# A change to a kernel

A Trainium2 kernel in Tile for eight cores. Each change is traced through the code before it is run; then its result is given, and at the end why.

## The inputs

From the reference program:

~~~python
D_MODEL = 1024
BATCH = 1
SEQ = 512
DEPTH = 1
RET_HEADS = 4
RET_HEAD_DIM = 128
RET_WIDTH = RET_HEADS * RET_HEAD_DIM
RET_CHUNK = 128
RET_ROPE_BASE = 10000.0
ATT_HEADS = 8
ATT_HEAD_DIM = 64
ATT_WIDTH = ATT_HEADS * ATT_HEAD_DIM
ATT_ROT_DIM = ATT_HEAD_DIM // 4
ATT_ROPE_BASE = 500000.0
MOBA_BLOCK = 256
MOBA_TOPK = 3
QUERY_BLOCK = 128
MIX_WIDTH = RET_WIDTH + ATT_WIDTH
IN_WIDTH = 4 * RET_WIDTH + 3 * ATT_WIDTH
FFN_DIM = 2816
NORM_EPS = 1e-6
kernel_name = "hybrid_retention_moba_macaron"
_drawn_inputs = setup_float32
def setup_float32(seed: int = 0) -> dict:
    key = jax.random.key(0)
    ks = jax.random.split(key, 16)
    L = DEPTH
    def w(k, shape, fan_in):
        return jax.random.normal(k, shape, jnp.float32) * fan_in ** -0.5
    def gain(k, shape):
        return 1.0 + 0.02 * jax.random.normal(k, shape, jnp.float32)
    return {
        "x": jax.random.normal(ks[0], (BATCH, SEQ, D_MODEL), jnp.float32),
        "ffn1_norm_w": gain(ks[1], (L, D_MODEL)),
        "ffn1_w_gate": w(ks[2], (L, D_MODEL, FFN_DIM), D_MODEL),
        "ffn1_w_up": w(ks[3], (L, D_MODEL, FFN_DIM), D_MODEL),
        "ffn1_w_down": w(ks[4], (L, FFN_DIM, D_MODEL), FFN_DIM),
        "mix_norm_w": gain(ks[5], (L, D_MODEL)),
        "w_in": w(ks[6], (L, D_MODEL, IN_WIDTH), D_MODEL),
        "ret_out_beta": gain(ks[7], (L, RET_WIDTH)),
        "q_norm_w": gain(ks[8], (L, ATT_HEAD_DIM)),
        "k_norm_w": gain(ks[9], (L, ATT_HEAD_DIM)),
        "att_out_beta": gain(ks[10], (L, ATT_WIDTH)),
        "w_out": w(ks[11], (L, MIX_WIDTH, D_MODEL), MIX_WIDTH),
        "ffn2_norm_w": gain(ks[12], (L, D_MODEL)),
        "ffn2_w_gate": w(ks[13], (L, D_MODEL, FFN_DIM), D_MODEL),
        "ffn2_w_up": w(ks[14], (L, D_MODEL, FFN_DIM), D_MODEL),
        "ffn2_w_down": w(ks[15], (L, FFN_DIM, D_MODEL), FFN_DIM),
    }
def setup_float32(seed=0):
    import zlib
    import numpy as np
    out = dict(_drawn_inputs(seed))
    spreads = {}
    factors = {'ffn1_norm_w': 4.677,
     'ret_out_beta': 8.0,
     'q_norm_w': 5.873,
     'k_norm_w': 5.07,
     'att_out_beta': 4.955,
     'ffn2_norm_w': 8.0}
    for name, (base, spread) in spreads.items():
        noise = np.random.default_rng([zlib.crc32(name.encode()), seed]).standard_normal(out[name].shape)
        drawn = base * np.exp(spread * noise) if base else spread * noise
        out[name] = __import__('jax').numpy.asarray(drawn.astype(out[name].dtype))
    for name, factor in factors.items():
        out[name] = (out[name] * factor).astype(out[name].dtype)
    return out
def setup_inputs():
    return {k: jnp.asarray(v).astype(jnp.bfloat16) for k, v in setup_float32(0).items()}
~~~

## The kernel

This version passes the check below. Lines that stand in the diff are not repeated here, as marked.

~~~python
import numpy as np
import ml_dtypes
import concourse.bass as bass
from concourse import mybir
# ... lines 5 to 19 stand in the diff
        "ffn1_w_up": (None, None, C8),
        "ffn1_w_down": (None, C8, None),
        "ffn2_w_gate": (None, None, C8),
        "ffn2_w_up": (None, None, C8),
        "ffn2_w_down": (None, C8, None),
        "ret_out_beta": (None, C8),
        "att_out_beta": (None, C8),
    }
def _consts():
    bf = ml_dtypes.bfloat16
    p = np.arange(128)
    ident = np.eye(128, dtype=np.float32)
    sel = (p[:, None] % 16 == np.arange(16)[None, :]).astype(np.float32)
    ones = np.full((128, 128), 1.0 / 1024, np.float32)
    cmask = np.where(p[None, :] <= p[:, None], 0.0, NEG).astype(np.float32)
    cb = np.concatenate([ident, sel, ones, cmask], axis=1).astype(bf)
    tok = np.arange(512, dtype=np.float64)
    inv = 10000.0 ** (-np.arange(64, dtype=np.float64) * 2.0 / 128)
    ang = tok[:, None] * inv[None, :]
    rt = np.concatenate([np.cos(ang), np.sin(ang)], axis=1)
    inv2 = 500000.0 ** (-np.arange(8, dtype=np.float64) * 2.0 / 16)
    ang2 = tok[:, None] * inv2[None, :]
    at = np.concatenate([np.cos(ang2), np.sin(ang2)], axis=1)
    tab = np.concatenate([rt, at], axis=1).astype(np.float32)
    tab = tab.reshape(4, 128, 144).transpose(1, 0, 2).copy()
    dec = np.zeros((4, 128, 512), np.float64)
    for h in range(4):
# ... lines 47 to 53 stand in the diff
    x = ins["x"][0]
    out = outs[0][0]
    cb_np, tab_np, dec_np, id_np = _consts()
    cb_d = nc.inline_tensor(cb_np, name="cbt")
    tab_d = nc.inline_tensor(tab_np, name="tabt")
    dec_d = nc.inline_tensor(dec_np, name="dect")
# ... lines 60 to 109 stand in the diff
            (256, 64, pid * 64 + 2048), (320, 64, pid * 64 + 2560),
            (384, 64, pid * 64 + 1024), (448, 64, (hd * 4 + 1 - pid) * 64 + 1024),
            (512, 64, pid * 64 + 1536), (576, 64, pid * 64 + 3072),
# ... lines 113 to 149 stand in the diff
                inc = cc.remote_dma_broadcast_einops(dst, src, remote_sem=sm, rearrange="R (S p) f -> S (R p) f")
                cc.wait_inc(sm, inc, acquire=[dst])
            def ag(dst, src, pat):
# ... lines 153 to 238 stand in the diff
            akT = one.tile([64, 512], FP, name="akT")
            vv = one.tile([128, 4, 128], FP, name="vv")
            av = one.tile([128, 4, 64], FP, name="av")
# ... lines 242 to 311 stand in the diff
                P.matmul(pa[:, 0:n], aqT[:, c], akT[:, 0:n], start=True, stop=False)
                P.matmul(pa[:, T * 128:n], ident, cmask, start=False, stop=True)
                pr = psum()
                for J in range(T + 1):
# ... lines 316 to 377 stand in the diff
                    V.scalar_tensor_tensor(out=f_[:, k * 512:(k + 1) * 512], in0=ps[0:16, :], scalar=32.0,
# ... lines 379 to 410 stand in the diff
~~~

## The check

Each version is built for the chip and then run in the instruction-level simulator with its race detector on. The run must end, and the outputs must be finite and agree with the reference within bounds. A version can fail by a data race, a semaphore race, a deadlock, NaN or inf, wrong values, a read of memory that it has not written, or a refusal by the build. The simulator fills memory that was never written with NaN and refuses most reads of bytes that still belong to an earlier tile. Tile gives a tile its slot at its first write; tiles of one tag take their slots in the order in which the code first writes them, while other ready work may be reordered; a deadlock over slots is found when the kernel is built.

## Change 1, to the kernel above

~~~diff
--- before.py
+++ after.py
@@ -5,15 +5,14 @@
 BF = mybir.dt.bfloat16
 FP = mybir.dt.float16
 F32 = mybir.dt.float32
-I32 = mybir.dt.int32
 ACT = mybir.ActivationFunctionType
 ALU = mybir.AluOpType
 AX = mybir.AxisListType
+ET = mybir.EngineType
 C8 = ("core_a", "core_b", "hbm")
 GROUPS = [list(range(8))]
 EPS = 1e-6
 NEG = -1e30
-FS = [(0, 128), (128, 128), (256, 96)]
 def input_shard_spec():
     return {
         "ffn1_w_gate": (None, None, C8),
@@ -47,7 +46,34 @@
         lg = np.log(1.0 - 2.0 ** (-5.0 - h))
         diff = np.arange(512)[None, :] - p[:, None]
         dec[h] = np.where(diff >= 0, np.exp(np.maximum(diff, 0) * lg), 0.0) * 128 ** -0.5
-    return cb, tab.reshape(128, 576), dec.astype(bf), ident
+    return cb, tab.reshape(128, 576), dec.astype(np.float32), ident
+class Plan:
+    def __init__(self):
+        self.u = {}
+    def add(self, name, emit, dur, deps=(), at=0.0):
+        self.u[name] = dict(emit=emit, dur=dur, deps=list(deps), at=at)
+    def order(self):
+        succ = {n: [] for n in self.u}
+        for n, d in self.u.items():
+            for m, lat in d["deps"]:
+                succ[m].append((n, lat))
+        tail = {}
+        for n in reversed(list(self.u)):
+            tail[n] = self.u[n]["dur"] + max([lat + tail[m] for m, lat in succ[n]], default=0.0)
+        done, t, left, seq = {}, 0.0, list(self.u), []
+        while left:
+            ready = {}
+            for n in left:
+                if all(m in done for m, _ in self.u[n]["deps"]):
+                    ready[n] = max([self.u[n]["at"]] + [done[m] + lat for m, lat in self.u[n]["deps"]])
+            first = min(ready.values())
+            t = max(t, first)
+            n = max((k for k in ready if ready[k] <= t + 0.1), key=lambda k: tail[k])
+            t = max(t, ready[n]) + self.u[n]["dur"]
+            done[n] = t
+            left.remove(n)
+            seq.append(n)
+        return seq, t
 def kernel(tc, ins, outs):
     nc = tc.nc
     V, S, P, G = nc.vector, nc.scalar, nc.tensor, nc.gpsimd
@@ -60,50 +86,57 @@
     id_d = nc.inline_tensor(id_np, name="idt")
     with (
         tc.sbuf_pool(name="one", bufs=1) as one,
-        tc.sbuf_pool(name="wk", bufs=2) as wk,
+        tc.sbuf_pool(name="wk", bufs=4) as wk,
         tc.psum_pool(name="ps", bufs=8) as psp,
     ):
         def psum():
             return psp.tile([128, 512], F32, name="bank")
-        def psum_bf(dt=FP):
+        def psum_h(dt=FP):
             return psp.tile([128, 1024], dt, name="bankb", tag="bank")
+        xt = [one.tile([128, 1024], BF, name=f"xt{t}") for t in range(4)]
+        cb = one.tile([128, 400], BF, name="cb")
+        ident, sel, ones, cmask = cb[:, 0:128], cb[:, 128:144], cb[:, 144:272], cb[:, 272:400]
+        w1 = [one.tile([128, 8, 384], BF, name=f"w1_{i}") for i in range(2)] + [one.tile([128, 3, 1024], BF, name="w1_2")]
+        w2 = [one.tile([128, 8, 384], BF, name=f"w2_{i}") for i in range(2)] + [one.tile([128, 3, 1024], BF, name="w2_2")]
+        vec = one.tile([25, 128], BF, name="vec")
+        eps = one.tile([128, 1], F32, name="eps")
+        xown = one.tile([64, 1024], BF, name="xown")
+        win = one.tile([128, 8, 640], BF, name="win")
+        tab = one.tile([128, 4, 144], F32, name="tab")
+        dec = one.tile([128, 512], F32, name="dec")
+        qkw = one.tile([128, 2, 64], BF, name="qkw")
+        idf = one.tile([128, 128], F32, name="idf")
+        wo = one.tile([128, 1024], BF, name="wo")
+        V.memset(eps[:], EPS)
+        for w in (w1, w2):
+            for i in range(2):
+                G.memset(w[i][:, :, 352:384], 0.0)
+            G.memset(w[2][96:128, 2, :], 0.0)
+        def load_gu(w, src):
+            r = src[0].rearrange("(t p) f -> p t f", p=128)
+            return [nc.sync.dma_start(out=w[:, q * 4:q * 4 + 4, 0:352], in_=r[:, q * 4:q * 4 + 4, :]) for q in range(2)]
+        def load_d(w, src):
+            return [nc.sync.dma_start(out=w[:, 0:2, :], in_=src[0][0:256, :].rearrange("(t p) f -> p t f", p=128)),
+                    nc.sync.dma_start(out=w[0:96, 2, :], in_=src[0][256:352, :])]
+        def load_x(t):
+            nc.sync.dma_start(out=xt[t][:], in_=x[t * 128:(t + 1) * 128, :])
+        load_x(0)
+        nc.sync.dma_start(out=cb[:], in_=cb_d[:, :])
+        nc.scalar.dma_start(out=vec[0:8, :], in_=ins["ffn1_norm_w"][0].rearrange("(a b) -> a b", b=128))
+        nc.scalar.dma_start(out=vec[8:16, :], in_=ins["mix_norm_w"][0].rearrange("(a b) -> a b", b=128))
+        nc.scalar.dma_start(out=vec[16:24, :], in_=ins["ffn2_norm_w"][0].rearrange("(a b) -> a b", b=128))
+        nc.scalar.dma_start(out=vec[24:25, 0:64], in_=ins["ret_out_beta"][:, :])
+        nc.scalar.dma_start(out=vec[24:25, 64:128], in_=ins["att_out_beta"][:, :])
+        load_gu(w1[0], ins["ffn1_w_gate"])
+        load_x(1)
+        load_gu(w1[1], ins["ffn1_w_up"])
+        load_x(2)
+        load_d(w1[2], ins["ffn1_w_down"])
+        load_x(3)
         pid = nc.sync.partition_id()
         hd = pid // 2
-        cb = one.tile([128, 400], BF, name="cb")
-        nc.sync.dma_start(out=cb[:], in_=cb_d[:, :])
-        ident, sel, ones, cmask = cb[:, 0:128], cb[:, 128:144], cb[:, 144:272], cb[:, 272:400]
-        identh = one.tile([128, 128], FP, name="identh")
-        V.tensor_copy(identh[:], ident)
-        xt = [one.tile([128, 1024], BF, name=f"xt{t}") for t in range(4)]
-        for t in range(2):
-            nc.sync.dma_start(out=xt[t][:], in_=x[t * 128:(t + 1) * 128, :])
-        vec = one.tile([25, 128], BF, name="vec")
-        for i, k in enumerate(["ffn1_norm_w", "mix_norm_w", "ffn2_norm_w"]):
-            nc.scalar.dma_start(out=vec[i * 8:(i + 1) * 8, :], in_=ins[k][0].rearrange("(a b) -> a b", b=128))
-        nc.scalar.dma_start(out=vec[24:25, 0:64], in_=ins["ret_out_beta"][:, :])
-        nc.scalar.dma_start(out=vec[24:25, 64:128], in_=ins["att_out_beta"][:, :])
-        wg1 = one.tile([128, 8, 352], BF, name="wg1")
-        wu1 = one.tile([128, 8, 352], BF, name="wu1")
-        wg2 = one.tile([128, 8, 352], BF, name="wg2")
-        wu2 = one.tile([128, 8, 352], BF, name="wu2")
-        wd1 = one.tile([128, 3, 1024], BF, name="wd1")
-        wd2 = one.tile([128, 3, 1024], BF, name="wd2")
-        def load_gu(w, src):
-            r = src[0].rearrange("(t p) f -> p t f", p=128)
-            for q in range(2):
-                nc.sync.dma_start(out=w[:, q * 4:q * 4 + 4, :], in_=r[:, q * 4:q * 4 + 4, :])
-        def load_d(w, src):
-            nc.sync.dma_start(out=w[:, 0:2, :], in_=src[0][0:256, :].rearrange("(t p) f -> p t f", p=128))
-            nc.sync.dma_start(out=w[0:96, 2, :], in_=src[0][256:352, :])
-        load_gu(wg1, ins["ffn1_w_gate"])
-        load_gu(wu1, ins["ffn1_w_up"])
-        for t in range(2, 4):
-            nc.sync.dma_start(out=xt[t][:], in_=x[t * 128:(t + 1) * 128, :])
-        load_d(wd1, ins["ffn1_w_down"])
-        xown = one.tile([64, 1024], BF, name="xown")
         for t in range(4):
             nc.sync.dma_start(out=xown[t * 16:(t + 1) * 16, :], in_=x[bass.ds(pid * 16 + t * 128, 16), :])
-        win = one.tile([128, 8, 640], BF, name="win")
         w_in = ins["w_in"][0].rearrange("(t p) f -> p t f", p=128)
         cols = [
             (0, 128, hd * 128), (128, 128, hd * 128 + 512),
@@ -113,37 +146,26 @@
         ]
         for o, n, src in cols:
             nc.sync.dma_start(out=win[:, :, o:o + n], in_=w_in[:, :, bass.ds(src, n)])
-        tab = one.tile([128, 4, 144], F32, name="tab")
         nc.sync.dma_start(out=tab[:].rearrange("p a b -> p (a b)"), in_=tab_d[:, :])
-        dec = one.tile([128, 512], BF, name="dec")
         nc.sync.dma_start(out=dec[:], in_=dec_d[bass.ds(hd, 1), :, :].rearrange("a p f -> (a p) f"))
-        qkw = one.tile([128, 2, 64], BF, name="qkw")
         nc.sync.dma_start(out=qkw[:, 0, :], in_=ins["q_norm_w"][:, :].partition_broadcast(128).rearrange("p a b -> p (a b)"))
         nc.sync.dma_start(out=qkw[:, 1, :], in_=ins["k_norm_w"][:, :].partition_broadcast(128).rearrange("p a b -> p (a b)"))
-        idf = one.tile([128, 128], F32, name="idf")
         nc.sync.dma_start(out=idf[:], in_=id_d[:, :])
-        wo = one.tile([128, 1024], BF, name="wo")
         w_out = ins["w_out"][0]
         nc.sync.dma_start(out=wo[0:64, :], in_=w_out[bass.ds(pid * 64, 64), :])
         nc.sync.dma_start(out=wo[64:128, :], in_=w_out[bass.ds(pid * 64 + 512, 64), :])
-        load_gu(wg2, ins["ffn2_w_gate"])
-        load_gu(wu2, ins["ffn2_w_up"])
-        load_d(wd2, ins["ffn2_w_down"])
+        late = load_gu(w2[0], ins["ffn2_w_gate"]) + load_gu(w2[1], ins["ffn2_w_up"]) + load_d(w2[2], ins["ffn2_w_down"])
+        def after(dma, inst):
+            tc.add_manual_dep(dma.ins, inst.ins.name, mybir.DependencyInfo(mybir.DependencyClass.Sync, mybir.DependencyReason.DATA),
+                              reason="later weights stay behind the first exchanges")
         rcv = [[one.tile([128, 1024], FP, name=f"rcv{s}_{t}") for t in range(4)] for s in range(3)]
-        agb = [[one.tile([128, 8, 256], FP, name=f"agb{s}_{h}") for h in range(2)] for s in range(2)]
+        agb = [[one.tile([128, 8, 128], FP, name=f"agb{s}_{t}") for t in range(4)] for s in range(2)]
         fin = [one.tile([128, 1024], BF, name=f"fin{t}") for t in range(4)]
         shared = [r[:] for s in rcv for r in s] + [a[:] for s in agb for a in s] + [f[:] for f in fin]
-        def rsqrt(v, shape, tg):
-            y = wk.tile(shape, F32, name="rs_y" + tg)
-            t_ = wk.tile(shape, F32, name="rs_t" + tg)
-            V.tensor_scalar(out=y[:].bitcast(I32), in0=v.bitcast(I32), scalar1=-0.5, scalar2=float(0x5F3759DF),
-                            op0=ALU.mult, op1=ALU.add)
-            for _ in range(3):
-                V.tensor_tensor(out=t_[:], in0=y[:], in1=y[:], op=ALU.mult)
-                V.scalar_tensor_tensor(out=t_[:], in0=t_[:], scalar=-0.5, in1=v, op0=ALU.mult, op1=ALU.mult)
-                V.scalar_tensor_tensor(out=y[:], in0=t_[:], scalar=1.5, in1=y[:], op0=ALU.add, op1=ALU.mult)
-            return y
-        with tc.collective(replica_groups=GROUPS, shared_outs=shared, sems=20) as cc:
+        with (
+            tc.collective(replica_groups=GROUPS, shared_outs=shared, sems=24) as cc,
+            tc.manual_schedule(engines={ET.PE, ET.DVE, ET.Activation, ET.Pool}),
+        ):
             sems = list(cc.sems)
             def a2a(dst, src):
                 sm = sems.pop()
@@ -153,86 +175,102 @@
                 sm = sems.pop()
                 inc = cc.remote_dma_broadcast_einops(dst, src, remote_sem=sm, repeat=pat)
                 cc.wait_inc(sm, inc, acquire=[dst])
+            def rsqrt(out_, v, scale, tg):
+                l_ = wk.tile([128, v.shape[1]], F32, name="ln" + tg)
+                S.activation(out=l_[:], in_=v, func=ACT.Ln, scale=scale, bias=eps[:])
+                S.activation(out=out_, in_=l_[:], func=ACT.Exp, scale=-0.5)
+            plan = Plan()
+            identh = one.tile([128, 128], FP, name="identh")
             wv = one.tile([128, 25], F32, name="wv")
-            pv = psum_bf(BF)
-            P.transpose(pv[:, 0:25], vec[:], ident[0:25, 0:25])
-            V.tensor_copy(wv[:], pv[:, 0:25])
-            xnT = [one.tile([128, 8, 256], FP, name=f"xnT{h}") for h in range(2)]
-            def prep(t):
-                junk = wk.tile([128, 1024], BF, name="junk")
+            wh = one.tile([128, 1], F32, name="wh")
+            xnT = [one.tile([128, 8, 128], FP, name=f"xnT{h}") for h in range(4)]
+            def u_wv():
+                pv = psum_h(BF)
+                P.transpose(pv[:, 0:25], vec[:], ident[0:25, 0:25])
+                V.tensor_copy(wv[:], pv[:, 0:25])
+                V.tensor_copy(identh[:], ident)
+            def u_prep(t):
+                junk = wk.tile([128, 1024], BF, name="junk", bufs=1)
                 v = wk.tile([128, 1], F32, name="v0")
                 S.activation(out=junk[:], in_=xt[t][:], func=ACT.Square, accum_out=v[:])
-                V.tensor_scalar(out=v[:], in0=v[:], scalar1=1.0 / 1024, scalar2=EPS, op0=ALU.mult, op1=ALU.add)
-                r = rsqrt(v[:], [128, 1], "1")
-                xn = wk.tile([128, 1024], FP, name="xn")
-                V.tensor_scalar(out=xn[:], in0=xt[t][:], scalar1=r[:], scalar2=None, op0=ALU.mult)
-                pt = psum_bf()
-                for dt in range(8):
-                    P.transpose(pt[:, dt * 128:(dt + 1) * 128], xn[:, dt * 128:(dt + 1) * 128], identh[:])
-                V.tensor_tensor(out=xnT[t // 2][:, :, (t % 2) * 128:(t % 2) * 128 + 128],
-                                in0=pt[:].rearrange("p (a b) -> p a b", a=8),
-                                in1=wv[:, 0:8].unsqueeze(2).to_broadcast([128, 8, 128]), op=ALU.mult)
-            xoT = [one.tile([128, 8, 32], F32, name=f"xoT{h}") for h in range(2)]
-            def prep_own():
-                pt = psum_bf(BF)
+                r = wk.tile([128, 1], F32, name="r0")
+                rsqrt(r[:], v[:], 1.0 / 1024, "0")
+                dg = wk.tile([128, 128], FP, name="dg")
+                V.tensor_scalar(out=dg[:], in0=ident, scalar1=r[:], scalar2=None, op0=ALU.mult)
+                for k in range(2):
+                    pt = psum()
+                    for d in range(4):
+                        dt = k * 4 + d
+                        P.matmul(pt[:, d * 128:(d + 1) * 128], xt[t][:, dt * 128:(dt + 1) * 128], dg[:], start=True, stop=True)
+                    V.tensor_tensor(out=xnT[t][:, k * 4:k * 4 + 4, :], in0=pt[:].rearrange("p (a b) -> p a b", a=4),
+                                    in1=wv[:, k * 4:k * 4 + 4].unsqueeze(2).to_broadcast([128, 4, 128]), op=ALU.mult)
+            xoT = one.tile([128, 8, 64], F32, name="xoT")
+            def u_own():
+                pt = psum_h(BF)
                 for dt in range(8):
                     P.transpose(pt[:, dt * 64:(dt + 1) * 64], xown[:, dt * 128:(dt + 1) * 128], ident[0:64, 0:64])
-                for h in range(2):
-                    V.tensor_copy(xoT[h][:], pt[:, 0:512].rearrange("p (a b) -> p a b", a=8)[:, :, h * 32:h * 32 + 32])
-            def ffn_half(s, h, rhs, wg, wu, wd):
-                hT = wk.tile([128, 3, 256], FP, name="hT")
-                for f, (fo, fs) in enumerate(FS):
-                    ps = psum()
+                S.copy(xoT[:].rearrange("p a b -> p (a b)"), pt[:, 0:512])
+            st = {}
+            def u_gate(s, T, rhs, w):
+                pg = psum()
+                for f in range(3):
                     for dt in range(8):
-                        P.matmul(ps[0:fs, 0:256], wg[:, dt, fo:fo + fs], rhs(dt), start=dt == 0, stop=dt == 7)
+                        P.matmul(pg[:, f * 128:(f + 1) * 128], w[0][:, dt, f * 128:(f + 1) * 128], rhs(dt), start=dt == 0, stop=dt == 7)
+                e = wk.tile([128, 384], F32, name="e")
+                S.activation(out=e[:], in_=pg[:, 0:384], func=ACT.Exp, scale=-1.0)
+                V.tensor_scalar(out=e[:], in0=e[:], scalar1=1.0, scalar2=None, op0=ALU.add)
+                V.reciprocal(e[:], e[:])
+                st[s, T] = pg, e
+            def u_up(s, T, rhs, w):
+                pg, e = st[s, T]
+                pu = psum()
+                for f in range(3):
                     for dt in range(8):
-                        P.matmul(ps[0:fs, 256:512], wu[:, dt, fo:fo + fs], rhs(dt), start=dt == 0, stop=dt == 7)
-                    sg = wk.tile([128, 256], F32, name="sg")
-                    S.activation(out=sg[0:fs, :], in_=ps[0:fs, 0:256], func=ACT.Silu)
-                    V.scalar_tensor_tensor(out=hT[0:fs, f, :], in0=ps[0:fs, 256:512], scalar=1.0 / 64, in1=sg[0:fs, :],
-                                           op0=ALU.mult, op1=ALU.mult)
-                for t in range(2):
-                    y = wk.tile([128, 1024], FP, name="y")
-                    for n in range(2):
-                        ps = psum()
-                        for f, (fo, fs) in enumerate(FS):
-                            P.matmul(ps[:], hT[0:fs, f, t * 128:(t + 1) * 128], wd[0:fs, f, n * 512:(n + 1) * 512],
-                                     start=f == 0, stop=f == 2)
-                        if n == 0:
-                            S.copy(y[:, 0:512], ps[:])
-                        else:
-                            V.tensor_copy(y[:, 512:1024], ps[:])
-                    a2a(rcv[s][h * 2 + t][:], y[:])
-            def reduce_half(s, h, res, scale, wcol):
+                        P.matmul(pu[:, f * 128:(f + 1) * 128], w[1][:, dt, f * 128:(f + 1) * 128], rhs(dt), start=dt == 0, stop=dt == 7)
+                V.scalar_tensor_tensor(out=e[:], in0=pg[:, 0:384], scalar=1.0 / 64, in1=e[:], op0=ALU.mult, op1=ALU.mult)
+                hT = wk.tile([128, 384], FP, name="hT")
+                V.tensor_tensor(out=hT[:], in0=pu[:, 0:384], in1=e[:], op=ALU.mult)
+                st[s, T] = hT
+            def u_down(s, T, n, w):
+                hT = st[s, T]
+                if n == 0:
+                    st["y", s, T] = wk.tile([128, 1024], FP, name="y", bufs=3)
+                y = st["y", s, T]
                 ps = psum()
-                p3 = ps[:, 0:256].rearrange("p (a b) -> p a b", a=8)
-                for t in range(2):
-                    for dt in range(8):
-                        P.matmul(p3[:, dt, t * 16:(t + 1) * 16], rcv[s][h * 2 + t][:, dt * 128:(dt + 1) * 128], sel,
-                                 start=True, stop=True)
-                x1 = one.tile([128, 8, 32], F32, name=f"xr{s}_{h}")
-                V.scalar_tensor_tensor(out=x1[:], in0=p3, scalar=scale, in1=res, op0=ALU.mult, op1=ALU.add)
-                sq = wk.tile([128, 8, 32], BF, name="sq")
+                for f in range(3):
+                    P.matmul(ps[:], hT[:, f * 128:(f + 1) * 128], w[2][:, f, n * 512:(n + 1) * 512], start=f == 0, stop=f == 2)
+                evac(y, ps, n)
+                if n == 1:
+                    a2a(rcv[s][T][:], y[:])
+            def evac(y, ps, n):
+                if n == 0:
+                    S.copy(y[:, 0:512], ps[:])
+                else:
+                    V.tensor_copy(y[:, 512:1024], ps[:])
+            def u_sum(s, T, res, scale, wcol):
+                ps = psum()
+                p3 = ps[:, 0:128].rearrange("p (a b) -> p a b", a=8)
+                for dt in range(8):
+                    P.matmul(p3[:, dt, :], rcv[s][T][:, dt * 128:(dt + 1) * 128], sel, start=True, stop=True)
+                x1 = one.tile([128, 8, 16], F32, name=f"xr{s}_{T}")
+                i = V.scalar_tensor_tensor(out=x1[:], in0=p3, scalar=scale, in1=res(), op0=ALU.mult, op1=ALU.add)
+                sq = wk.tile([128, 8, 16], BF, name="sq")
                 S.activation(out=sq[:], in_=x1[:], func=ACT.Square)
-                xw = wk.tile([128, 8, 32], F32, name="xw")
-                G.tensor_tensor(out=xw[:], in0=x1[:], in1=wv[:, wcol:wcol + 8].unsqueeze(2).to_broadcast([128, 8, 32]), op=ALU.mult)
+                xw = wk.tile([128, 8, 16], F32, name="xw", bufs=4)
+                V.tensor_tensor(out=xw[:], in0=x1[:], in1=wv[:, wcol:wcol + 8].unsqueeze(2).to_broadcast([128, 8, 16]), op=ALU.mult)
+                st["x", s, T] = x1, sq, xw
+                return i
+            def u_norm(s, T):
+                x1, sq, xw = st["x", s, T]
                 pm = psum()
                 for dt in range(8):
-                    P.matmul(pm[:, 0:32], ones, sq[:, dt, :], start=dt == 0, stop=dt == 7)
-                v = wk.tile([128, 32], F32, name="v32")
-                V.tensor_scalar(out=v[:], in0=pm[:, 0:32], scalar1=EPS, scalar2=None, op0=ALU.add)
-                r = rsqrt(v[:], [128, 32], "32")
-                hn = wk.tile([128, 256], FP, name="hn")
-                if s == 0:
-                    for t in range(2):
-                        V.tensor_tensor(out=hn[:].rearrange("p (k d t) -> p d t k", k=16, d=8)[:, :, t, :],
-                                        in0=xw[:, :, t * 16:t * 16 + 16],
-                                        in1=r[:, t * 16:t * 16 + 16].unsqueeze(1).to_broadcast([128, 8, 16]), op=ALU.mult)
-                else:
-                    V.tensor_tensor(out=hn[:].rearrange("p (d c) -> p d c", d=8), in0=xw[:],
-                                    in1=r[:].unsqueeze(1).to_broadcast([128, 8, 32]), op=ALU.mult)
-                ag(agb[s][h][:], hn[:], "R p c -> S p R c")
-                return x1
+                    P.matmul(pm[:, 0:16], ones, sq[:, dt, :], start=dt == 0, stop=dt == 7)
+                r = wk.tile([128, 16], F32, name="r16")
+                rsqrt(r[:], pm[:, 0:16], 1.0, "16")
+                hn = wk.tile([128, 128], FP, name="hn")
+                pat = "p (k d) -> p d k" if s == 0 else "p (d k) -> p d k"
+                V.tensor_tensor(out=hn[:].rearrange(pat, d=8), in0=xw[:], in1=r[:].unsqueeze(1).to_broadcast([128, 8, 16]), op=ALU.mult)
+                ag(agb[s][T][:], hn[:], "R p c -> S p R c")
             qT = one.tile([128, 512], FP, name="qT")
             kT = one.tile([128, 512], FP, name="kT")
             aqT = one.tile([64, 512], FP, name="aqT")
@@ -242,70 +280,79 @@
             gs = one.tile([128, 4, 64], F32, name="gs")
             aC = one.tile([128, 4, 2, 64], F32, name="aC")
             aS = one.tile([128, 4, 2, 16], F32, name="aS")
-            def rope_tables():
-                w_ = qkw[:].unsqueeze(1).to_broadcast([128, 4, 2, 64])
-                G.tensor_copy(aC[:], w_)
+            def u_tables():
+                V.tensor_scalar(out=qkw[:, 0, :], in0=qkw[:, 0, :], scalar1=0.125, scalar2=None, op0=ALU.mult)
+                G.tensor_copy(aC[:], qkw[:].unsqueeze(1).to_broadcast([128, 4, 2, 64]))
                 for k in range(2):
                     c_ = tab[:, :, 128:136]
                     s_ = tab[:, :, 136:144]
-                    w1 = qkw[:, k, 0:8].unsqueeze(1).to_broadcast([128, 4, 8])
-                    w2 = qkw[:, k, 8:16].unsqueeze(1).to_broadcast([128, 4, 8])
-                    G.tensor_tensor(out=aC[:, :, k, 0:8], in0=c_, in1=w1, op=ALU.mult)
-                    G.tensor_tensor(out=aC[:, :, k, 8:16], in0=c_, in1=w2, op=ALU.mult)
-                    G.tensor_tensor(out=aS[:, :, k, 0:8], in0=s_, in1=w2, op=ALU.mult)
+                    wa = qkw[:, k, 0:8].unsqueeze(1).to_broadcast([128, 4, 8])
+                    wb = qkw[:, k, 8:16].unsqueeze(1).to_broadcast([128, 4, 8])
+                    G.tensor_tensor(out=aC[:, :, k, 0:8], in0=c_, in1=wa, op=ALU.mult)
+                    G.tensor_tensor(out=aC[:, :, k, 8:16], in0=c_, in1=wb, op=ALU.mult)
+                    G.tensor_tensor(out=aS[:, :, k, 0:8], in0=s_, in1=wb, op=ALU.mult)
                     G.tensor_scalar(out=aS[:, :, k, 0:8], in0=aS[:, :, k, 0:8], scalar1=-1.0, scalar2=None, op0=ALU.mult)
-                    G.tensor_tensor(out=aS[:, :, k, 8:16], in0=s_, in1=w1, op=ALU.mult)
-            def proj(T):
-                h, t = T // 2, T % 2
-                a5 = agb[0][h][:].rearrange("p r (k d t) -> p (r k) d t", k=16, d=8)
-                p1, p2 = psum(), psum()
-                for dt in range(8):
-                    l_ = a5[:, :, dt, t]
-                    P.matmul(p1[:], l_, win[:, dt, 0:512], start=dt == 0, stop=dt == 7)
-                    P.matmul(p2[:, 0:128], l_, win[:, dt, 512:640], start=dt == 0, stop=dt == 7)
-                S.copy(vv[:, T, :], p1[:, 384:512])
-                th = wk.tile([128, 64], F32, name="th")
-                S.activation(out=th[:], in_=p2[:, 0:64], func=ACT.Tanh, scale=0.5)
-                S.copy(av[:, T, :], p2[:, 64:128])
-                V.scalar_tensor_tensor(out=gs[:, T, :], in0=th[:], scalar=1.0, in1=p2[:, 0:64], op0=ALU.add, op1=ALU.mult)
+                    G.tensor_tensor(out=aS[:, :, k, 8:16], in0=s_, in1=wa, op=ALU.mult)
+            def u_proj(T, q):
+                a4 = agb[0][T][:].rearrange("p r (k d) -> p (r k) d", k=16)
+                if q == 0:
+                    st["p", T] = psum(), psum()
+                p1, p2 = st["p", T]
+                for dt in (2 * q, 2 * q + 1):
+                    P.matmul(p1[:], a4[:, :, dt], win[:, dt, 0:512], start=dt == 0, stop=dt == 7)
+                    i = P.matmul(p2[:, 0:128], a4[:, :, dt], win[:, dt, 512:640], start=dt == 0, stop=dt == 7)
+                return i
+            def u_post(T):
+                p1, p2 = st["p", T]
                 aqk = p1[:, 256:384].rearrange("p (k d) -> p k d", k=2)
                 v = wk.tile([128, 2], F32, name="v2")
-                jk = wk.tile([128, 64], FP, name="jk")
+                jk = wk.tile([128, 64], BF, name="jk")
                 for k in range(2):
                     S.activation(out=jk[:], in_=aqk[:, k, :], func=ACT.Square, accum_out=v[:, k:k + 1])
-                V.tensor_scalar(out=v[:], in0=v[:], scalar1=1.0 / 64, scalar2=EPS, op0=ALU.mult, op1=ALU.add)
-                r = rsqrt(v[:], [128, 2], "2")
-                rot = wk.tile([128, 4, 64], F32, name="rot")
+                r = wk.tile([128, 2], F32, name="r2")
+                rsqrt(r[:], v[:], 1.0 / 64, "2")
+                rot = wk.tile([128, 4, 64], F32, name="rot", bufs=2)
                 rk4 = p1[:, 0:256].rearrange("p (k h d) -> p k h d", k=2, h=2)
                 cos4 = tab[:, T, 0:64].unsqueeze(1).to_broadcast([128, 4, 64])
                 V.tensor_tensor(out=rot[:], in0=p1[:, 0:256].rearrange("p (k d) -> p k d", k=4), in1=cos4, op=ALU.mult)
-                u = wk.tile([128, 2, 2, 64], F32, name="u")
+                u = wk.tile([128, 2, 2, 64], F32, name="u", bufs=2)
                 sin2 = tab[:, T, 64:128].unsqueeze(1).to_broadcast([128, 2, 64])
                 V.scalar_tensor_tensor(out=u[:, :, 0, :], in0=rk4[:, :, 1, :], scalar=-1.0, in1=sin2, op0=ALU.mult, op1=ALU.mult)
                 V.tensor_tensor(out=u[:, :, 1, :], in0=rk4[:, :, 0, :], in1=sin2, op=ALU.mult)
                 qk = wk.tile([128, 384], FP, name="qk")
-                G.tensor_tensor(out=qk[:, 0:256], in0=rot[:].rearrange("p a b -> p (a b)"),
+                qa = qk[:, 256:384].rearrange("p (k d) -> p k d", k=2)
+                xn = wk.tile([128, 2, 64], F32, name="xna", bufs=2)
+                V.tensor_tensor(out=xn[:], in0=aqk, in1=r[:].unsqueeze(2).to_broadcast([128, 2, 64]), op=ALU.mult)
+                V.tensor_tensor(out=qk[:, 0:256], in0=rot[:].rearrange("p a b -> p (a b)"),
                                 in1=u[:].rearrange("p a b c -> p (a b c)"), op=ALU.add)
-                xn = wk.tile([128, 2, 64], F32, name="xna")
-                V.tensor_tensor(out=xn[:], in0=aqk, in1=r[:].unsqueeze(2).to_broadcast([128, 2, 64]), op=ALU.mult)
                 ua = wk.tile([128, 2, 16], F32, name="ua")
-                G.tensor_tensor(out=ua[:, :, 0:8], in0=xn[:, :, 8:16], in1=aS[:, T, :, 0:8], op=ALU.mult)
-                G.tensor_tensor(out=ua[:, :, 8:16], in0=xn[:, :, 0:8], in1=aS[:, T, :, 8:16], op=ALU.mult)
-                qa = qk[:, 256:384].rearrange("p (k d) -> p k d", k=2)
-                V.tensor_tensor(out=xn[:], in0=xn[:], in1=aC[:, T, :, :], op=ALU.mult)
-                G.tensor_copy(qa[:, :, 16:64], xn[:, :, 16:64])
-                G.tensor_tensor(out=qa[:, :, 0:16], in0=xn[:, :, 0:16], in1=ua[:], op=ALU.add)
-                pt = psum_bf()
+                xc = wk.tile([128, 2, 16], F32, name="xc")
+                V.tensor_tensor(out=ua[:, :, 0:8], in0=xn[:, :, 8:16], in1=aS[:, T, :, 0:8], op=ALU.mult)
+                V.tensor_tensor(out=ua[:, :, 8:16], in0=xn[:, :, 0:8], in1=aS[:, T, :, 8:16], op=ALU.mult)
+                V.tensor_tensor(out=xc[:], in0=xn[:, :, 0:16], in1=aC[:, T, :, 0:16], op=ALU.mult)
+                V.tensor_tensor(out=qa[:, :, 16:64], in0=xn[:, :, 16:64], in1=aC[:, T, :, 16:64], op=ALU.mult)
+                V.tensor_tensor(out=qa[:, :, 0:16], in0=xc[:], in1=ua[:], op=ALU.add)
+                S.copy(vv[:, T, :], p1[:, 384:512])
+                eg = wk.tile([128, 64], F32, name="eg")
+                S.activation(out=eg[:], in_=p2[:, 0:64], func=ACT.Exp, scale=-1.0)
+                S.copy(av[:, T, :], p2[:, 64:128])
+                V.tensor_scalar(out=eg[:], in0=eg[:], scalar1=1.0, scalar2=None, op0=ALU.add)
+                V.reciprocal(eg[:], eg[:])
+                V.tensor_tensor(out=gs[:, T, :], in0=p2[:, 0:64], in1=eg[:], op=ALU.mult)
+                st["qk", T] = qk
+            def u_tr(T):
+                qk = st["qk", T]
+                pt = psum_h()
+                P.transpose(pt[0:64, 256:384], qk[:, 256:320], identh[:])
+                P.transpose(pt[0:64, 384:512], qk[:, 320:384], identh[:])
                 P.transpose(pt[:, 0:128], qk[:, 0:128], identh[:])
                 P.transpose(pt[:, 128:256], qk[:, 128:256], identh[:])
-                P.transpose(pt[0:64, 256:384], qk[:, 256:320], identh[:])
-                P.transpose(pt[0:64, 384:512], qk[:, 320:384], identh[:])
                 c = slice(T * 128, T * 128 + 128)
+                S.copy(aqT[:, c], pt[0:64, 256:384])
+                V.tensor_copy(akT[:, c], pt[0:64, 384:512])
                 S.copy(qT[:, c], pt[:, 0:128])
                 V.tensor_copy(kT[:, c], pt[:, 128:256])
-                S.copy(aqT[:, c], pt[0:64, 256:384])
-                V.tensor_copy(akT[:, c], pt[0:64, 384:512])
-            def mix(T):
+            def u_score(T):
                 n = (T + 1) * 128
                 c = slice(T * 128, T * 128 + 128)
                 pa = psum()
@@ -316,62 +363,73 @@
                     m = T - J
                     P.matmul(pr[:, m * 128:(m + 1) * 128], kT[:, J * 128:(J + 1) * 128], qT[:, c], start=True, stop=True)
                 nm = wk.tile([128, 1], F32, name="nm")
-                V.reduce_max(nm[:], pa[:, 0:n], axis=AX.X)
-                V.tensor_scalar(out=nm[:], in0=nm[:], scalar1=-0.125, scalar2=None, op0=ALU.mult)
+                V.tensor_reduce(out=nm[:], in_=pa[:, 0:n], op=ALU.max, axis=AX.X, negate=True)
                 pe = wk.tile([128, 512], FP, name="pe")
                 ls = wk.tile([128, 1], F32, name="ls")
-                S.activation(out=pe[:, 0:n], in_=pa[:, 0:n], func=ACT.Exp, bias=nm[:], scale=0.125, accum_out=ls[:])
-                st = wk.tile([128, 512], FP, name="st")
-                V.tensor_tensor(out=st[:, 0:n], in0=pr[:, 0:n], in1=dec[:, 0:n], op=ALU.mult)
-                pt = psum_bf()
+                S.activation(out=pe[:, 0:n], in_=pa[:, 0:n], func=ACT.Exp, bias=nm[:], accum_out=ls[:])
+                s_ = wk.tile([128, 512], FP, name="st")
+                V.tensor_tensor(out=s_[:, 0:n], in0=pr[:, 0:n], in1=dec[:, 0:n], op=ALU.mult)
+                il = wk.tile([128, 2], F32, name="il")
+                V.memset(il[:, 0:1], 1.0)
+                V.reciprocal(il[:, 1:2], ls[:])
+                st["a", T] = pe, s_, il
+            def u_pt(T):
+                n = (T + 1) * 128
+                pe, s_, il = st["a", T]
+                pt = psum_h()
                 for J in range(T + 1):
                     P.transpose(pt[:, J * 128:(J + 1) * 128], pe[:, J * 128:(J + 1) * 128], identh[:])
                 pT = wk.tile([128, 512], FP, name="pT")
                 V.tensor_copy(pT[:, 0:n], pt[:, 0:n])
+                st["pT", T] = pT
+            def u_pv(T):
+                pe, s_, il = st["a", T]
+                pT = st["pT", T]
                 po = psum()
                 for J in range(T + 1):
                     m = T - J
-                    P.matmul(po[:, 0:128], st[:, m * 128:(m + 1) * 128], vv[:, J, :], start=J == 0, stop=J == T)
+                    P.matmul(po[:, 0:128], s_[:, m * 128:(m + 1) * 128], vv[:, J, :], start=J == 0, stop=J == T)
                 for J in range(T + 1):
                     P.matmul(po[:, 128:192], pT[:, J * 128:(J + 1) * 128], av[:, J, :], start=J == 0, stop=J == T)
-                il = wk.tile([128, 2], F32, name="il")
-                V.memset(il[:, 0:1], 1.0)
-                V.reciprocal(il[:, 1:2], ls[:])
                 ss = wk.tile([128, 2], F32, name="ss")
-                jk = wk.tile([128, 128], FP, name="jk2")
+                jk = wk.tile([128, 128], BF, name="jk2", bufs=2)
                 S.activation(out=jk[:], in_=po[:, 0:128], func=ACT.Square, accum_out=ss[:, 0:1])
                 S.activation(out=jk[:, 0:64], in_=po[:, 128:192], func=ACT.Square, scale=il[:, 1:2], accum_out=ss[:, 1:2])
-                V.tensor_scalar(out=ss[:, 0:1], in0=ss[:, 0:1], scalar1=1.0 / 128, scalar2=EPS, op0=ALU.mult, op1=ALU.add)
-                V.tensor_scalar(out=ss[:, 1:2], in0=ss[:, 1:2], scalar1=1.0 / 64, scalar2=EPS, op0=ALU.mult, op1=ALU.add)
-                r = rsqrt(ss[:], [128, 2], "2")
-                V.tensor_tensor(out=r[:], in0=r[:], in1=il[:], op=ALU.mult)
+                l_ = wk.tile([128, 2], F32, name="lnm")
+                S.activation(out=l_[:, 0:1], in_=ss[:, 0:1], func=ACT.Ln, scale=1.0 / 128, bias=eps[:])
+                S.activation(out=l_[:, 1:2], in_=ss[:, 1:2], func=ACT.Ln, scale=1.0 / 64, bias=eps[:])
+                r = wk.tile([128, 2], F32, name="rm")
+                S.activation(out=r[:], in_=l_[:], func=ACT.Exp, scale=-0.5)
                 mx = wk.tile([128, 128], FP, name="mx")
                 V.scalar_tensor_tensor(out=mx[:, 0:64], in0=po[:, 0:64], scalar=r[:, 0:1], in1=gs[:, T, :], op0=ALU.mult, op1=ALU.mult)
-                V.tensor_scalar(out=mx[:, 64:128], in0=po[:, 128:192], scalar1=r[:, 1:2], scalar2=None, op0=ALU.mult)
-                pm = psum_bf()
-                P.transpose(pm[:, 0:128], mx[:], identh[:])
+                V.tensor_scalar(out=mx[:, 64:128], in0=po[:, 128:192], scalar1=r[:, 1:2], scalar2=il[:, 1:2], op0=ALU.mult, op1=ALU.mult)
+                st["mx", T] = mx
+            def u_tm(T):
+                pm = psum_h()
+                P.transpose(pm[:, 0:128], st["mx", T][:], identh[:])
                 mT = wk.tile([128, 128], FP, name="mT")
                 V.tensor_scalar(out=mT[:], in0=pm[:, 0:128], scalar1=wv[:, 24:25], scalar2=None, op0=ALU.mult)
-                y = wk.tile([128, 1024], FP, name="y")
+                st["mT", T] = mT
+            def u_wo(T):
+                mT = st["mT", T]
+                y = wk.tile([128, 1024], FP, name="y", bufs=3)
                 for k in range(2):
                     pw = psum()
                     P.matmul(pw[:], mT[:], wo[:, k * 512:(k + 1) * 512], start=True, stop=True)
-                    if k == 0:
-                        S.copy(y[:, 0:512], pw[:])
-                    else:
-                        V.tensor_copy(y[:, 512:1024], pw[:])
+                    evac(y, pw, k)
                 a2a(rcv[1][T][:], y[:])
-            def xtok(T, x2):
+            def u_xtok(T):
+                x2 = st["x", 1, T][0]
                 xo = one.tile([16, 1024], F32, name=f"xo{T}")
-                t = T % 2
                 for k in range(2):
                     pt = psum()
                     for d in range(4):
-                        P.transpose(pt[0:16, d * 128:(d + 1) * 128], x2[:, k * 4 + d, t * 16:(t + 1) * 16], idf[:])
+                        P.transpose(pt[0:16, d * 128:(d + 1) * 128], x2[:, k * 4 + d, :], idf[:])
                     S.copy(xo[:, k * 512:(k + 1) * 512], pt[0:16, :])
-                return xo
-            def final(T, xo):
-                f_ = wk.tile([16, 1024], BF, name="f_")
+                st["xo", T] = xo
+            def u_final(T):
+                xo = st["xo", T]
+                f_ = wk.tile([16, 1024], BF, name="f_", bufs=2)
                 for k in range(2):
                     ps = psum()
                     P.matmul(ps[0:16, :], sel, rcv[2][T][:, k * 512:(k + 1) * 512], start=True, stop=True)
@@ -379,32 +437,45 @@
                                            in1=xo[:, k * 512:(k + 1) * 512], op0=ALU.mult, op1=ALU.add)
                 ag(fin[T][:], f_[:], "R p f -> S (R p) f")
                 nc.sync.dma_start(out=out[T * 128:(T + 1) * 128, :], in_=fin[T][:])
-            prep(0)
-            prep(1)
-            ffn_half(0, 0, lambda dt: xnT[0][:, dt, :], wg1, wu1, wd1)
-            prep(2)
-            prep(3)
-            prep_own()
-            V.tensor_scalar(out=wv[0:64, 24:25], in0=wv[0:64, 24:25], scalar1=0.5, scalar2=None, op0=ALU.mult)
-            rope_tables()
-            ffn_half(0, 1, lambda dt: xnT[1][:, dt, :], wg1, wu1, wd1)
-            x1a = reduce_half(0, 0, xoT[0][:], 32.0, 8)
-            proj(0)
-            proj(1)
-            x1b = reduce_half(0, 1, xoT[1][:], 32.0, 8)
-            mix(0)
-            mix(1)
-            proj(2)
-            proj(3)
-            x2a = reduce_half(1, 0, x1a[:], 1.0, 16)
-            mix(2)
-            mix(3)
-            def rhs2(h):
-                a5 = agb[1][h][:].rearrange("p r (d t k) -> p d t r k", d=8, t=2)
-                return lambda dt: a5[:, dt, :, :, :]
-            ffn_half(2, 0, rhs2(0), wg2, wu2, wd2)
-            x2b = reduce_half(1, 1, x1b[:], 1.0, 16)
-            xo = [xtok(0, x2a), xtok(1, x2a), xtok(2, x2b), xtok(3, x2b)]
-            ffn_half(2, 1, rhs2(1), wg2, wu2, wd2)
+            ev = {}
+            plan.add("wv", u_wv, 0.1)
             for T in range(4):
-                final(T, xo[T])
+                plan.add(f"pp{T}", lambda T=T: u_prep(T), 0.6, [("wv", 0.2)] + ([(f"pp{T-1}", 0.0)] if T else []),
+                         at=[2.5, 6.0, 8.5, 11.0][T])
+            plan.add("own", u_own, 0.4, [("pp3", 0.0)], at=15.0)
+            plan.add("tab", u_tables, 0.0, at=20.0)
+            def ffn(s, T, rhs, w, first):
+                plan.add(f"G{s}{T}", lambda: u_gate(s, T, rhs, w), 1.6, first)
+                plan.add(f"U{s}{T}", lambda: u_up(s, T, rhs, w), 1.6, [(f"G{s}{T}", 0.0)])
+                plan.add(f"D{s}{T}0", lambda: u_down(s, T, 0, w), 0.8, [(f"U{s}{T}", 1.3)])
+                plan.add(f"D{s}{T}1", lambda: u_down(s, T, 1, w), 0.8, [(f"D{s}{T}0", 0.0)])
+            for T in range(4):
+                ffn(0, T, lambda dt, T=T: xnT[T][:, dt, :], w1, [(f"pp{T}", 1.5)])
+            for T in range(4):
+                def sum0(T=T):
+                    ev["S", T] = u_sum(0, T, lambda: xoT[:, :, T * 16:T * 16 + 16], 32.0, 8)
+                def pr(T, q):
+                    ev["P", T] = u_proj(T, q)
+                    if q == 3:
+                        u_post(T)
+                plan.add(f"S0{T}", sum0, 0.25, [(f"D0{T}1", 2.4), ("own", 0.5)])
+                plan.add(f"O0{T}", lambda T=T: u_norm(0, T), 0.15, [(f"S0{T}", 1.0)])
+                for q in range(4):
+                    plan.add(f"P{T}{q}", lambda T=T, q=q: pr(T, q), 0.66, [(f"P{T}{q-1}", 0.0)] if q else [(f"O0{T}", 2.8)])
+                plan.add(f"T{T}", lambda T=T: u_tr(T), 0.25, [(f"P{T}3", 2.6), ("tab", 0.0)])
+                plan.add(f"C{T}", lambda T=T: u_score(T), 0.15 + 0.14 * T, [(f"T{k}", 0.6) for k in range(T + 1)])
+                plan.add(f"E{T}", lambda T=T: u_pt(T), 0.06 * (T + 1), [(f"C{T}", 1.3 + 0.2 * T)])
+                plan.add(f"V{T}", lambda T=T: u_pv(T), 0.1 * (T + 1), [(f"E{T}", 0.6)])
+                plan.add(f"M{T}", lambda T=T: u_tm(T), 0.06, [(f"V{T}", 1.9)])
+                plan.add(f"W{T}", lambda T=T: u_wo(T), 0.53, [(f"M{T}", 0.5)])
+                plan.add(f"S1{T}", lambda T=T: u_sum(1, T, lambda: st["x", 0, T][0][:], 1.0, 16), 0.25, [(f"W{T}", 2.4)])
+                plan.add(f"O1{T}", lambda T=T: u_norm(1, T), 0.15, [(f"S1{T}", 1.0)])
+                plan.add(f"X{T}", lambda T=T: u_xtok(T), 0.4, [(f"S1{T}", 0.5)])
+            for T in range(4):
+                ffn(2, T, lambda dt, T=T: agb[1][T][:].rearrange("p r (d k) -> p d r k", d=8)[:, dt, :, :], w2, [(f"O1{T}", 2.8)])
+                plan.add(f"Z{T}", lambda T=T: u_final(T), 0.55, [(f"D2{T}1", 2.4), (f"X{T}", 0.3)])
+            seq, total = plan.order()
+            for n in seq:
+                plan.u[n]["emit"]()
+            for i, key in enumerate([("S", 0), ("S", 0), ("S", 1), ("S", 1), ("S", 2), ("S", 2)]):
+                after(late[i], ev[key])
~~~

### Trace

1. Hunks in order.
 - Header: `I32` and `FS` go, `ET` arrives. `dec` becomes float32 on both host and chip. `Plan` orders emission on the host.
 - Pools: `wk` goes to 4 buffers, with overrides (`y` 3, `junk` 1). PSUM keeps 8 banks under tag "bank".
 - Loads: gate/up weights are padded to 384 columns and the third down block to 128 rows. The `late` loads get manual edges.
 - Exchange: `agb` is now per token tile, `sems=24`, and `manual_schedule` covers four engines.
 - Units: the Newton rsqrt becomes Ln/Exp; Silu and Tanh become Exp plus reciprocal. Normalisation uses a diagonal matmul, and the 0.125 moves into `qkw`.
 - Tail: units are added to the plan and emitted in its order.

2. Padding. `G.memset(w[i][:, :, 352:384], 0.0)` fills the columns the DMA omits, and `w[2][96:128, 2, :]` fills the rows. A padded gate is 0, so `e` is 1, the reciprocal of 2 is 0.5, and 0·0.5 gives 0; the padded `hT` rows are zero. Every byte read by `w[2][:, f, ...]` has a writer.

3. Numerics. Silu is g/(1+exp(-g)). The ffn2 gain is about 8, so over 1.4 million gates the extreme is near 42, and exp(42) is finite in fp32. The old `gs` was twice silu with 0.5 put into `wv[0:64,24]`; both factors are gone. For attention, `qkw[:, 0, :]` is scaled by 0.125 before `aC` and `aS` are built, so the Exp loses its scale and `nm` becomes a negated max. The normalised row sum still uses `il[:,1:2]` once in the Ln path and once as `scalar2`. These agree.

4. Layout. `dg` is diag(r), so `xt.T @ dg` is the normalised transpose. For s=0 `hn` is stored as (k d), and `a4` reads `(r k) d` with r stride 128 = 16·8, which merges. For s=1 it is stored (d k) and read `[:, dt]` as 8×16 columns in (r, k) order. `xoT[:, :, T*16:...]` matches `xown` rows `t*16`. These close.

5. Semaphores. There are 12 `a2a` calls (three stages × 4 tiles) and 12 `ag` calls (two stages × 4, plus 4 `fin`), making 24 pops against `sems=24`. None is reused.

6. Is `aC` written before `u_post` reads it? `P{T}3` calls `u_post`, but only `T{T}` names "tab". The plan must be run.
 - wv ends 0.1, pp0 3.1, G00 6.2, pp1 6.8, U00 8.4; then pp2, G01, G02, pp3, U01, G03, U02, U03, ending at 19.3.
 - The pair at 8.4 versus 8.5 sits on a float edge. The other choice still ends with all four U before any D.
 - D000, D010, D020, D030, D001, D011, D021, D031 end at 25.7, then own at 26.1. S00 is ready only at 26.6, so `tab` (ready 20) is picked at 26.1.
 - P00 is ready at 30.8. `u_tables` is emitted first, so the missing dependency does no harm.

7. Does the `y` tag (3 buffers) lock up? D000, D010, D020 and D030 each begin a `y` before any is sent.
 - The fourth `S.copy(y[:, 0:512], ps[:])` waits on ACT for y0's release, which follows `a2a` in D001.
 - D001 needs three PE matmuls into another bank, then `V.tensor_copy(y[:, 512:1024], ps[:])` on DVE. Neither waits on the blocked ACT copy, and `evac` with n=1 uses no ACT.
 - The send's issuing engine is inside a builder call that is not printed. Unless it sits on ACT, y0 is sent and ACT resumes. The printed lines show no cycle.

8. PSUM banks in the projection phase. O00..O03 end near 28.0, 28.5, 28.7, 29.5, so P00 is ready at 30.8, P10 31.3, P20 31.5, P30 32.3. A `P{T}0` has a larger tail than any `P{T}1`, so the order is P00, P10, P20, P30 (end 33.44), then all q=1, q=2, q=3.
 - Four pairs `psum(), psum()` make exactly 8 live banks. Does a ninth allocation come before a `u_post`? P33 ends at 41.36 and T0 is ready at 39.38+2.6 = 41.98, so none does.
 - `u_post` allocates no bank. T0's `psum_h` waits for `u_post(0)`, already earlier on ACT and DVE. It closes with no bank to spare.
 - Four `qk` tiles are live by then against 4 buffers.

9. Attention order: T0, T1, C0, T2, C1, T3, C2, E0, C3, E1, V0, V1, E2, V2, E3, M0, V3, M1, W0, M2, W1, W2, M3, W3. The tags `pe`, `st`, `pT`, `il`, `mx`, `mT` are made four times each with 4 buffers. `u_score` opens at most two banks that its own ACT/DVE work frees. W3's `y` waits for W0's send, which is already issued.

10. Last phase: S1, X and O1 finish by about 55.7; then G20..G23 run before any U. That holds 4 `pg` banks and 4 `e` tiles, and each U adds a `pu` freed by DVE in the same unit. U20..U23 make 4 `hT`. Then D200..D230 and D201..D231 repeat step 7's pattern with no other unit between. It closes the same way.

11. Accumulation bits. The three f-groups in `pg` run one after another, and each later `start` clears bits only after the earlier group is finished. The Trainium skill's PSUM page says a `first_mm` clears the bank's bits and not its data, so finished columns survive. `p1` and `p2`, which interleave, have separate banks.

12. Manual edges. `late` has 2+2+2 entries and six keys; `ev["S", 0..2]` is set by `sum0`. The loads feed only G2/U2/D2, which come after S0, so an edge making them wait forms no cycle. SP is outside the manual set, and only the output stores come later on it in the printed code.

13. SBUF, bytes per partition.
 - `one`: xt 8192, cb 800, w1 and w2 36864, vec through wo about 19744, rcv 24576, agb 16384, fin 8192, the remainder (including xnT 8192, xr 4096 and xo 16384) about 40.3 thousand; in all about 155070.
 - `wk`: e 6144, hT 3072, y 6144, qk 3072, pe/st/pT 12288, f_ 4096, junk 2048, rot and u 4096, the others about 11264, small columns about 2048; in all about 54272.
 - The sum is about 209340. The skill's SBUF page leaves about 208 KiB, 212992 bytes, so it fits by some 3.6 KB.

14. Operands. No DVE operation has two PSUM tensors; `u_up` pairs `pg` with `e`, then `pu` with `e`. Pool's compute reads only `qkw`, `tab`, `aS`. Accumulator outputs are fp32. The `negate=True` keyword is a builder detail that the printed lines cannot settle.

15. Weighing. No certain fault appears. The riskiest new access is the fourth `y` in `u_down`, closed by `V.tensor_copy(y[:, 512:1024], ps[:])` running on DVE while ACT waits; the eight live projection banks come next, closed by `u_post` taking none. The forecast is a pass, with the unseen engine of the sends as the remaining doubt.

Verdict before the run: it passes the check (chance of passing: 73 in 100).

### Result

The version passed the check.

## Why change 1 passed

A near version deadlocked:

~~~text
concourse.bass_interp.DeadlockException: Deadlock detected!
Tile hT_505 (needed by I-506, InstTensorTensor from kernel.py::232) is waiting for a slot of tag 'hT' (without tag= or offset=, a tile's tag is its name) of pool 'wk' (bufs=2); all of that tag's slots are held by hT_320, hT_398.
If the tiles on a line above must be live at the same time, raise bufs= for their tag or give some of them another tag.
Core 0, ins I-167, InstDMACopy from kernel.py::117 deadlocked waiting for instruction I-619, InstTensorScalarPtr from kernel.py::256 to complete in instruction I-167
[cut]
~~~

From that version to this one (the hunks that bear on the fault; 8 others are left out):

~~~diff
--- before.py
+++ after.py
@@ -87,5 +87,5 @@
     with (
         tc.sbuf_pool(name="one", bufs=1) as one,
-        tc.sbuf_pool(name="wk", bufs=2) as wk,
+        tc.sbuf_pool(name="wk", bufs=4) as wk,
         tc.psum_pool(name="ps", bufs=8) as psp,
     ):
~~~

The easiest place to break is `hT`. In the emission order, the gate units G00 to G03 and the up units U00 to U03 all precede the down units, which run D000, D010, D020, D030 and then D001. Each `hT` is read in both `u_down(..., 0, ...)` and `u_down(..., 1, ...)`, so the first `hT` is not released before D001, and all four tiles live together. `tc.manual_schedule(engines={ET.PE, ...})` keeps the PE in that order.

With `bufs=2` the third `hT` (likely U02's) waits for D001's matmuls. They stand behind D020's on the PE, and D020 reads that third `hT`: a cycle. The message names this tile: `hT_505` needs a slot while `hT_320` and `hT_398` hold both. The I-167 DMA line looks like a consequence: a late weight load held by its manual edge to a `u_sum` instruction.

The line that keeps it right is `tc.sbuf_pool(name="wk", bufs=4)`, since `hT` has no override. Four slots hold the four tiles of the first stage, and again those of U20 to U23. The rule comes from the message: tiles live at once need as many slots. Why four are live comes from the code.

On a chip. No chip run of this version is shown, and a pass in the simulator leaves that open.

The trace in hindsight. Step 6 decided it by working out the order; its four U units before any D is what makes four `hT` live. The trace never tested `hT` in the first stage. Step 10 counts "U20..U23 make 4 `hT`" without setting it against the slots, and step 15 ranks `y` first, so the nearest risk was closed only by implication. Only the listed order in step 6 is off, on the float edge that it names: in double precision `t + 0.1` falls just below 8.5 after U00, so G01 runs before pp2 and U01 before G02, and the later times in that stage move 0.1 earlier. The gaps between `hT_320`, `hT_398` and `hT_505` in the near version fit this order. Step 6 says that the other choice also puts all four U before any D, so its conclusion stands.

Step 7 left the engine of the sends as a doubt, and step 14 left `negate=True`; the pass settles both for this build and simulator. The fit in step 13 also held. The eight live banks of step 8 were not the near version's fault, which its message places in `hT`.

To carry over. When emission order under a manual schedule is computed by a planner, run it by hand and count, for each tag, the tiles still awaiting their last reader when the next is first written; compare that with the tag's buffers, stage by stage.
